# A change to a kernel

A Trainium2 kernel in raw Bass. Each change is traced through the code before it is run; then its result is given, and at the end why.

## The inputs

From the reference program:

~~~python
D_MODEL = 1024
BATCH = 1
SEQ = 256
DEPTH = 1
DEC_BATCH = 1
DEC_SEQ = 1024
PAST_LEN = 128
D_MIX = D_MODEL
POOL_WIDTH = D_MIX // 2
POOL_WINDOWS = (2, 4, 8, 16)
POOL_GROUP = POOL_WIDTH // len(POOL_WINDOWS)
MLSTM_WIDTH = D_MIX - POOL_WIDTH
MLSTM_HEADS = 4
MLSTM_HEAD_DIM = MLSTM_WIDTH // MLSTM_HEADS
CHUNK = 128
N_GATE_COLS = 4 * MLSTM_HEADS
OFF_POOL = 0
OFF_Q = OFF_POOL + POOL_WIDTH
OFF_K = OFF_Q + MLSTM_WIDTH
OFF_V = OFF_K + MLSTM_WIDTH
OFF_O = OFF_V + MLSTM_WIDTH
OFF_G = OFF_O + MLSTM_WIDTH
P_IN = OFF_G + N_GATE_COLS
N_GROUPS = 4
EXPERTS_PER_GROUP = 8
N_EXPERTS = N_GROUPS * EXPERTS_PER_GROUP
TOP_K_INNER = 2
D_EXPERT = D_MODEL // 2
MOE_BLOCK = 128
EPS = 1e-6
kernel_name = "hymba_pool_mlstm_hmoe_encoder"
_drawn_inputs = setup_inputs
def setup_inputs(seed: int = 0) -> dict:
    key = jax.random.key(seed)
    ks = jax.random.split(key, 20)
    f32 = jnp.float32
    nrm = lambda k, shape, s: jax.random.normal(k, shape, f32) * s
    H = MLSTM_HEADS
    i_bias = nrm(ks[6], (DEPTH, 2 * H), 0.1)
    f_bias = jnp.tile(jnp.linspace(3.0, 6.0, H, dtype=f32), 2)[None, :] + nrm(ks[7], (DEPTH, 2 * H), 0.1)
    return {
        "x_prompt": nrm(ks[0], (BATCH, SEQ, D_MODEL), 1.0),
        "x_sample": nrm(ks[1], (DEC_BATCH, DEC_SEQ, D_MODEL), 1.0),
        "norm1_g": 1.0 + nrm(ks[2], (DEPTH, D_MODEL), 0.05),
        "w_in": nrm(ks[3], (DEPTH, D_MODEL, P_IN), D_MODEL ** -0.5),
        "pool_w": nrm(ks[4], (DEPTH, len(POOL_WINDOWS), POOL_GROUP, POOL_GROUP), POOL_GROUP ** -0.5),
        "pool_scale": 1.0 + nrm(ks[5], (DEPTH, POOL_WIDTH), 0.1),
        "gate_b": jnp.concatenate([i_bias, f_bias], axis=-1),
        "head_norm_g": 1.0 + nrm(ks[8], (DEPTH, MLSTM_WIDTH), 0.05),
        "w_out": nrm(ks[9], (DEPTH, D_MIX, D_MODEL), D_MIX ** -0.5),
        "norm2_g": 1.0 + nrm(ks[10], (DEPTH, D_MODEL), 0.05),
        "router_group_w": nrm(ks[11], (DEPTH, D_MODEL, N_GROUPS), D_MODEL ** -0.5),
        "router_group_b": nrm(ks[12], (DEPTH, N_GROUPS), 0.01),
        "router_expert_w": nrm(ks[13], (DEPTH, D_MODEL, N_GROUPS, EXPERTS_PER_GROUP), D_MODEL ** -0.5),
        "router_expert_b": nrm(ks[14], (DEPTH, N_GROUPS, EXPERTS_PER_GROUP), 0.01),
        "expert_w_gate": nrm(ks[15], (DEPTH, N_EXPERTS, D_MODEL, D_EXPERT), D_MODEL ** -0.5),
        "expert_w_up": nrm(ks[16], (DEPTH, N_EXPERTS, D_MODEL, D_EXPERT), D_MODEL ** -0.5),
        "expert_w_down": nrm(ks[17], (DEPTH, N_EXPERTS, D_EXPERT, D_MODEL), D_EXPERT ** -0.5),
        "final_norm_g": 1.0 + nrm(ks[18], (D_MODEL,), 0.05),
    }
def setup_inputs(seed=0):
    import zlib
    import numpy as np
    out = dict(_drawn_inputs(seed))
    spreads = {}
    factors = {'router_group_b': 3.399, 'router_expert_b': 3.554}
    for name, (base, spread) in spreads.items():
        noise = np.random.default_rng([zlib.crc32(name.encode()), seed]).standard_normal(out[name].shape)
        drawn = base * np.exp(spread * noise) if base else spread * noise
        out[name] = __import__('jax').numpy.asarray(drawn.astype(out[name].dtype))
    for name, factor in factors.items():
        out[name] = (out[name] * factor).astype(out[name].dtype)
    return out
~~~

## The kernel

This version passes the check below. Parts that the changes do not touch are left out, as marked.

~~~python
from contextlib import ExitStack
import numpy as np
import concourse.bass as bass
from concourse import mybir
F32 = mybir.dt.float32
F32R = mybir.dt.float32r
BF16 = mybir.dt.bfloat16
I32 = mybir.dt.int32
ALU = mybir.AluOpType
ACT = mybir.ActivationFunctionType
AX = mybir.AxisListType
P = 128
KB = 1024
EPS = 1e-6
MASKED = -1e30
def build(nc, x_prompt, x_sample, norm1_g, w_in, pool_w, pool_scale, gate_b, head_norm_g, w_out,
# ... lines 17 to 20 left out
    T = S0 + S1
    NT = T // P
    C0 = S0 // P
    KD = D // P
    NG = pool_w.shape[1]
    WINDOWS = (2, 4, 8, 16)
    H = head_norm_g.shape[1] // P
# ... lines 28 to 30 left out
    E = GR * EPG
    F = expert_w_gate.shape[3]
    KF = F // P
    NL = GR + E
    CAP = T
    SEGS = [(0, 512), (512, 512), (1024, 256)]
    assert (NT, KD, NG, H, KF, E) == (10, 8, 4, 4, 4, 32) and D == 1024
    xn2_dram = nc.dram_tensor("xn2_scratch", (2 * T, D), F32).ap()
    y_dram = nc.dram_tensor("expert_rows", (2 * T + P, D), F32).ap()
# ... lines 40 to 48 stand in the diff
    top = [base]
    def at(name, off, shape, dt):
        return nc.alloc_sbuf_tensor_at(name, shape, dt, offset=off)
    def const(name, shape, dt=F32):
        size = int(np.prod(shape[1:])) * (2 if dt == BF16 else 4)
        off = top[0]
# ... lines 55 to 79 left out
    ROWS = top[0]
    inter_rows = const("inter_rows", [P, T])
    negm_rows = const("negm_rows", [P, T])
    mixf = at("mixf", ROWS, [P, 2, KD, P], F32)
# ... lines 84 to 100 left out
    Q0 = W0 + 40 * KB
    qT = at("qT", Q0, [P, H, T], F32)
    kT = at("kT", Q0 + 20 * KB, [P, H, T], F32)
# ... lines 104 to 116 left out
    V0 = Q0 + 40 * KB + 4 * NT * H * (P + 1)
    ev = at("ev", V0, [P, 4, 512], F32)
    END = V0 + 8 * KB
    assert END <= nc.sbuf_usable_end, (END, nc.sbuf_usable_end, R0)
    h_fb = at("h_fb", X0, [P, 2, NT, MW], F32)
    wo_hi = at("wo_hi", X0 + 40 * KB, [P, KD, D], F32R)
    state = at("state", X0 + 72 * KB, [P, 2, H, P + 1], F32)
    dn = at("dn", X0 + 77 * KB, [P, 2, H], F32)
    rdn = at("rdn", X0 + 77 * KB + 64, [P, 2, H], F32)
# ... lines 126 to 144 stand in the diff
        c_off[0] += (int(np.prod(shape[1:])) * 4 + 31) // 32 * 32
        return at(name, off, shape, dt)
    mix_hi = [at("mix_hi0", W_ST, [P, KD, P], F32R), cbuf("mix_hi1", [P, KD, P], F32R)]
    mix_lo = [at("mix_lo0", W_ST + 4 * KB, [P, KD, P], F32R), cbuf("mix_lo1", [P, KD, P], F32R)]
# ... lines 149 to 156 left out
    def mbuf(name, shape, dt=F32):
        off = m_off[0]
# ... lines 159 to 179 left out
    psum = nc.alloc_psum_tensor("psum", [P, 8, 512], F32)
# ... lines 181 to 183 left out
    with ctx:
# ... lines 185 to 196 left out
        pads_zero, whi_done, wlo_done, proj_ready, act_took, gates_took, v_took = (
            sem(n) for n in ("pads_zero", "whi_done", "wlo_done", "proj_ready", "act_took", "gates_took", "v_took"))
        pooled, mixer_ready, ev_full = sem("pooled"), sem("mixer_ready"), sem("ev_full")
        g_abs, g_exp, g_ln, rows_ready, turned, dec_ready, cols_done, v_ones, inter_done, rows_out = (
            sem(n) for n in ("g_abs", "g_exp", "g_ln", "rows_ready", "turned", "dec_ready", "cols_done", "v_ones",
                             "inter_done", "rows_out"))
        blk_in = [sem(f"blk_in{i}") for i in range(5)]
        blk_out = [sem(f"blk_out{i}") for i in range(5)]
        masked, kq_ready, wgt_done, s_done = (sem(n) for n in ("masked", "kq_ready", "wgt_done", "s_done"))
        tile_in = [sem(f"tile_in{i}") for i in range(NT)]
        num_ready, kv_ready, rdn_done, state_done, h_done = (
            sem(n) for n in ("num_ready", "kv_ready", "rdn_done", "state_done", "h_done"))
# ... lines 209 to 213 left out
        hsum_done, hss_done, hroot_done, hrecip_done, hn_done, hT_ready, mixf_done, mixhi_done, mixlo_done = (
            sem(n) for n in ("hsum_done", "hss_done", "hroot_done", "hrecip_done", "hn_done", "hT_ready", "mixf_done",
                             "mixhi_done", "mixlo_done"))
# ... lines 217 to 237 left out
        U, G, U_LAST, O, K, Q, VV = 0, NG - 1, NG, NG + 1, NG + 1 + H, NG + 1 + 2 * H, NG + 1 + 3 * H
        NSL = VV + H
        COL = {U: 0, U_LAST: (NG - 1) * P, Q: PW, K: PW + MW, VV: PW + 2 * MW, O: PW + 3 * MW}
# ... lines 241 to 243 left out
        proj, mixer_after = [], {}
        NS = len(SEGS)
# ... lines 246 to 248 left out
        for first, count, kind in ((U_LAST, 1, "u"), (O, H, "o"), (K, H, "k"), (Q, H, "q")):
# ... lines 250 to 253 left out
        NPROJ = len(proj)
# ... lines 255 to 258 left out
        def act_results(n):
            return sum(kind in "ukq" for kind, _, _ in proj[:n])
        def bank_free(eng, n):
# ... lines 262 to 266 left out
            elif m < NPROJ and proj[m][0] == "o":
                eng.wait_ge(ev_full, place["o", proj[m][1] - O, proj[m][2]] + 1)
            elif m < NPROJ:
                eng.wait_ge(act_took, act_results(m + 1))
            else:
                eng.wait_ge(v_took, m - NPROJ + 1)
        ring = []
        for n, (kind, m, s) in enumerate(proj):
# ... lines 275 to 283 left out
        NU = 2 * NT
# ... lines 285 to 290 left out
            return step not in (C0 - 1, NT - 1)
# ... lines 292 to 323 stand in the diff
        def slot_loads(i, b):
# ... lines 325 to 339 left out
        def _(sp):
            def slice_in(m):
                if m >= 2:
                    sp.wait_ge(wlo_done, m - 1)
                if m == G:
                    sp.wait_ge(gate_slot_zero, 1)
                    for blk in range(4):
                        c = GATES + H * blk
                        sp.dma_start(w_st[:, m % 2, :, 32 * blk:32 * blk + H],
                                     w_in[0, :, c:c + H].rearrange("(p k) n -> p k n", k=KD)).then_inc(w_load[m % 2], 16)
                    return
                first = max(x for x in COL if x <= m)
                c = COL[first] + (m - first) * P
                sp.dma_start(w_st[:, m % 2, :, :],
                             w_in[0, :, c:c + P].rearrange("(p k) n -> p k n", k=KD)).then_inc(w_load[m % 2], 16)
            sp.dma_start(x_in[:, 0, :], tokens(0, x_prompt, x_sample)).then_inc(first_load, 16)
            sp.dma_start(g1_b[:, :], norm1_g[0:1, :].broadcast_to([P, D])).then_inc(g1_in, 16)
# ... lines 357 to 367 left out
            ):
                sp.dma_start(dst, src).then_inc(consts_in, 16)
            sp.wait_ge(bias_zero, 1)
            for d in range(2):
                for kind in range(2):
                    c = kind * 2 * H + d * H
                    sp.dma_start(gbias[32 * d:32 * d + H, kind:kind + 1],
                                 gate_b[0:1, c:c + H].rearrange("a h -> h a")).then_inc(consts_in, 16)
            for m in range(2, NSL - 2):
                slice_in(m)
                for kind, after, ready, rows in ((0, K + 1, rows_ready, negm_rows), (1, Q + 2, inter_done, inter_rows)):
                    if m == after:
# ... lines 380 to 388 stand in the diff
                if i == 0:
                    sp.wait_ge(rows_out, 16 * 4 * H // 2)
                    for j in range(4):
# ... lines 392 to 434 stand in the diff
                sp.dma_start(w_st[:, i % 2, :, :].rearrange("p k n -> p (k n)"),
                             w_out[0, i * P:(i + 1) * P, :]).then_inc(wo_load[i % 2], 16)
            def mixer_in(i):
                t = order[i]
# ... lines 439 to 444 left out
            def x_again(i):
                t = order[i]
                if i >= 2:
                    sp.wait_ge(x1_done, i - 1)
# ... lines 449 to 458 stand in the diff
                if i == N_EARLY - 1:
                    for j in range(N_EARLY, N_EARLY + 4):
# ... lines 461 to 484 stand in the diff
            sp.dma_start(g2_b[:, :], norm2_g[0:1, :].broadcast_to([P, D])).then_inc(g2_in, 16)
# ... lines 486 to 489 left out
            def piece_in(piece, src, d2):
                number, slot, _, _ = piece
                wait(sp, elo_done, number - NST + 1)
                dst = e_st[:, slot, :, :]
                sp.dma_start(dst if d2 else dst.rearrange("p a n -> p (a n)"), src).then_inc(e_load[slot], 16)
# ... lines 495 to 542 left out
        def _(pool):
# ... lines 544 to 571 left out
            pool.iota(rowval[:, :, :], pattern=[[T, 2], [P, NT]], base=0, channel_multiplier=1).then_inc(consts_done, 1)
# ... lines 573 to 580 left out
            for i, (kind, c, s) in enumerate(ring):
                a, n = SEGS[s]
                dram = ogate_dram if kind == "o" else pooled_dram
                pool.wait_ge(ev_full, i + 1)
# ... lines 585 to 593 stand in the diff
            def entries_out(i):
                pool.wait_ge(slots_done, i + 1)
                for k in range(2):
                    pool.indirect_dma_start(
                        out=list_dram, out_offset=bass.IndirectOffsetOnAxis(ap=slot_i[:, i, k:k + 1], axis=0),
                        in_=rowval[:, k, order[i]:order[i] + 1], in_offset=None).then_inc(list_out[i % 2], 16)
# ... lines 600 to 611 left out
            def rows_in(i, b):
                wait(pool, ext_ready, i - 1)
                if isinstance(i, int):
                    rows = rows_to[:, i:i + 1]
# ... lines 616 to 653 left out
        def _(pe):
# ... lines 655 to 661 left out
            def x_transposes(t):
# ... lines 663 to 665 left out
                for k in range(KD):
                    last = pe.transpose(psum[:, 4 + 2 * (t % 2) + k // 4, (k % 4) * P:(k % 4 + 1) * P],
                                        xn[:, t % 2, k:D:KD], ident[:, :])
                last.then_inc(xt_ready, 1)
# ... lines 670 to 673 left out
            def mix_pooled(g):
# ... lines 675 to 677 left out
                for s in range(len(SEGS)):
# ... lines 679 to 683 left out
                    parts = [(0, 0, S0), (S0, 1, a + n - S0)] if s == 0 else [(0, 1, n)]
                    for col, seq, m in parts:
                        first = pos[seq] + a + col - (S0 if seq else 0)
                        last = pe.matmul(out[:, col:col + m], wpool[:, g, :], u_ext[:, g, first:first + m],
                                         start=True, stop=True)
                    last.then_inc(mixer_ready, 1)
            def block_scores(i):
                ck, pair = BLOCKS[i]
# ... lines 692 to 698 stand in the diff
                    pe.wait_ge(s_done, i - 3)
                for hh_ in range(2):
                    pe.transpose(psum[:, 4 + i % 4, hh_ * P:(hh_ + 1) * P], kT[:, 2 * pair + hh_, tok], ident[:, :])
                for hh_ in range(2):
                    last = pe.matmul(psum[:, 4 + i % 4, (2 + hh_) * P:(3 + hh_) * P], kT[:, 2 * pair + hh_, tok],
                                     qT[:, 2 * pair + hh_, tok], start=True, stop=True)
                last.then_inc(kq_ready, 1)
            for n, (kind, m, s) in enumerate(proj):
# ... lines 707 to 710 left out
                for k in range(KD):
                    last = product3(psum[:, n % 4, 0:length], (w_hi[:, m % 4, k, :], w_lo[:, m % 4, k, :]),
                                    (xT_hi[:, k, a:a + length], xT_lo[:, k, a:a + length]), k == 0, k == KD - 1)
                last.then_inc(proj_ready, 1)
# ... lines 715 to 720 left out
                if kind == "o" and n + 1 < NPROJ and proj[n + 1][0] == "k":
                    pe.wait_ge(ev_full, place["a", NG - 1, 2] + 1)
# ... lines 723 to 733 left out
            for t in range(NT):
# ... lines 735 to 740 left out
                for k in range(KD):
                    tok = slice(t * P, (t + 1) * P)
                    last = product3(psum[:, n % 4, :], (xT_hi[:, k, tok], xT_lo[:, k, tok]),
                                    (w_hi[:, :, k, :], w_lo[:, :, k, :]), k == 0, k == KD - 1)
                last.then_inc(proj_ready, 1)
            def unit_rows(n):
                step, d, ck = unit(n)
                pe.wait_ge(tile_in[unit_sem(n)], units_signalled(unit_sem(n), n + 1))
                if n >= 2:
                    pe.wait_ge(h_done, n - 1)
                    wait(pe, state_done, states_kept(n - 1))
                for h in range(H):
# ... lines 753 to 755 left out
                    last = pe.matmul(out, unit_part(n, h), v[:, ck, h, :], start=from_zero(step), stop=True)
                last.then_inc(num_ready, 1)
                for h in range(H):
                    keys = unit_part(n, 2 * H + h) if d else kT[:, h, ck * P:(ck + 1) * P]
                    if carries(step):
                        last = pe.matmul(psum[:, 4 * (n % 2) + 2 + h // 2, (h % 2) * (P + 1):(h % 2 + 1) * (P + 1)],
                                         keys, v[:, ck, h, :], start=True, stop=True)
                if carries(step):
                    last.then_inc(kv_ready, 1)
            def h_transposes(i):
                pe.wait_ge(hn_done, i + 1)
# ... lines 767 to 773 stand in the diff
            pe.wait_ge(v_ones, 1)
# ... lines 775 to 785 stand in the diff
                for k in range(first, stop):
                    c = slice(half * 512, (half + 1) * 512)
                    last = product3(psum[:, 2 * (t % 2) + half, :], (mix_hi[t % 2][:, k, :], mix_lo[t % 2][:, k, :]),
                                    (wo_hi[:, k, c], wo_lo[:, k, c]), k == 0, k == KD - 1)
                if half == 1 and stop == KD:
                    last.then_inc(out_ready, 1)
            def x1_transposes(t):
# ... lines 793 to 795 left out
                for k in range(KD):
                    last = pe.transpose(psum[:, 5 + k // 4, (k % 4) * P:(k % 4 + 1) * P], x1[:, order[t], k:D:KD],
                                        ident[:, :])
                last.then_inc(x1T_ready, 1)
            def router(t):
# ... lines 801 to 806 left out
                for k in range(KD):
                    last = pe.matmul(psum[:, 7, 0:NL], x1T[:, k, :], rw[:, k, :], start=(k == 0), stop=(k == KD - 1))
                last.then_inc(logits_ready, 1)
# ... lines 810 to 815 left out
            pe.wait_ge(wolo_done, KD)
# ... lines 817 to 827 stand in the diff
                    x1_transposes(t - 1)
                if t + 2 < NT:
                    h_transposes(t + 2)
                if t < NT:
                    out_rows(t, 1, 0, 3)
# ... lines 833 to 838 left out
            for t in range(NT):
                last = pe.matmul(psum[:, 7, 128:128 + E], onesb[:, :], chosen[:, t, :], start=(t == 0), stop=(t == NT - 1))
            last.then_inc(count_ready, 1)
            def ex_transposes(i, b):
                pe.wait_ge(gx_load[b], slot_loads(i, b))
                wait(pe, exlo_done, i)
                for k in range(KD):
                    last = pe.transpose(psum[:, 2 + k // 4, (k % 4) * P:(k % 4 + 1) * P], gx[:, b, k:D:KD], ident[:, :])
                last.then_inc(ext_ready, 1)
            def gate_up(i, b):
                pe.wait_ge(exlo_done, i + 1)
                wait(pe, h_ready, i)
# ... lines 851 to 894 left out
        def _(act):
# ... lines 896 to 926 left out
            def take(n):
# ... lines 928 to 943 left out
                elif kind == "k":
# ... lines 945 to 948 left out
                    act.activation(kT[:, m - K, a:a + length], src, ACT.Copy, scale=float(P) ** -0.5).then_inc(act_took, 1)
                elif kind == "q":
                    act.activation(qT[:, m - Q, a:a + length], src, ACT.Copy).then_inc(act_took, 1)
# ... lines 952 to 965 left out
            def block_weights(i):
                ck, pair = BLOCKS[i]
                act.wait_ge(masked, i + 1)
# ... lines 969 to 975 stand in the diff
            act.activation(stat[:, 1, 0:1], epsc[:, :], ACT.Sqrt).then_inc(root_done, 1)
# ... lines 977 to 998 left out
            for t in range(NT):
                for i in blocks_with(t):
                    block_weights(i)
                act.wait_ge(proj_ready, NPROJ + t + 1)
                src = psum[:, (NPROJ + t) % 4, :].rearrange("p (h n) -> p h n", h=H)
# ... lines 1004 to 1006 left out
                act.activation(v[:, t, H - 1, 0:P], src[:, 0, :], ACT.Copy).then_inc(v_took, 1)
            def head_squares(i):
                t = order[i]
                act.wait_ge(hsum_done, i + 1)
                for h in range(H):
                    ins = act.activation(h_fb[:, 1, t, h * P:(h + 1) * P], h_fb[:, 0, t, h * P:(h + 1) * P],
                                         ACT.Square, accum_out=hstat[:, 0, i, h:h + 1])
                ins.then_inc(hss_done, 1)
            def head_roots(first, stop):
                act.wait_ge(hss_done, stop)
# ... lines 1017 to 1024 stand in the diff
                                         scale=hstat[:, 1, i, h:h + 1])
                ins.then_inc(hn_done, 1)
            def mix_hi_part(i):
                act.wait_ge(mixf_done, i + 1)
                if i == 0:
                    act.wait_ge(wolo_done, KD)
# ... lines 1031 to 1059 stand in the diff
                if i >= 1:
                    act.wait_ge(x1root_done, i)
                link(act.activation(sq_c[:, :], x1[:, order[i], :], ACT.Square, accum_out=stat[:, 2, i:i + 1]))
                act.activation(stat[:, 3, i:i + 1], stat[:, 2, i:i + 1], ACT.Sqrt, bias=epsc[:, :],
                               scale=1.0 / D).then_inc(x1root_done, 1)
            def x1T_part(i):
                act.wait_ge(x1T_ready, i + 1)
                if i >= 1:
                    act.wait_ge(logits_ready, i)
                for half in range(2):
# ... lines 1070 to 1083 stand in the diff
                    second_root(t - 1)
# ... lines 1085 to 1088 left out
                if t == NT:
# ... lines 1090 to 1099 stand in the diff
            act.activation(rgs[:, :, :], rgs[:, :, :], ACT.Exp)
            act.activation(rd21[:, :], rd21[:, :], ACT.Exp).then_inc(wexp_done, 1)
            def ex_hi_part(i, b):
                act.wait_ge(ext_ready, i + 1)
                for half in range(2):
                    ins = act.activation(ex_hi[:, b, 4 * half:4 * half + 4, :],
# ... lines 1106 to 1111 left out
            def y_half(i, b, whole):
                act.wait_ge(piece_used, whole)
                wait(act, y_out[b], outs_before(i, b))
                act.activation(yo[:, b, 0:512], psum[:, 4, :], ACT.Copy).then_inc(y_left, 1)
            def silu(i):
                act.wait_ge(piece_used, gu_piece(i, 7)[0] + 1)
                wait(act, h_ready, i)
# ... lines 1119 to 1162 left out
        def _(dve):
# ... lines 1164 to 1283 left out
            def block_products(i):
                ck, pair = BLOCKS[i]
                tok = slice(ck * P, (ck + 1) * P)
                st = stage_of(i)
# ... lines 1288 to 1303 stand in the diff
                    if s == 0:
                        dve.wait_ge(xlo_done, NT)
# ... lines 1306 to 1312 stand in the diff
                    block_products(i)
                if kind == "g" and s == NS - 1:
                    dve.wait_ge(gates_took, 3)
                    dve.scalar_tensor_tensor(out=g_e[:, :], in0=g_f[:, :], scalar=-1.0, in1=g_f[:, :],
                                             op0=ALU.mult, op1=ALU.min).then_inc(g_abs, 1)
                    gate_rows()
# ... lines 1319 to 1324 left out
            dve.tensor_tensor(rw[:, :, :], rw[:, :, :], g2_cols[:, :].unsqueeze(2).broadcast_to([P, KD, NL]),
                              ALU.mult).then_inc(rw_done, 1)
            for i in range(N_EARLY, NB):
                block_products(i)
            dve.wait_ge(proj_ready, NPROJ + NT)
            def heads_out(n):
                step, d, ck = unit(n)
# ... lines 1332 to 1354 left out
            def head_sum(i):
                t = order[i]
                dve.wait_ge(h_done, complete_after(t))
                dve.tensor_tensor(h_fb[:, 0, t, :], h_fb[:, 0, t, :], h_fb[:, 1, t, :], ALU.add).then_inc(hsum_done, 1)
            def head_reciprocal(part, first, stop):
                dve.wait_ge(hroot_done, part)
                dve.reciprocal(hstat[:, 1, first:stop, :], hstat[:, 1, first:stop, :]).then_inc(hrecip_done, 1)
            def mix(i):
                b = i % 2
# ... lines 1364 to 1370 stand in the diff
            def mix_lo_part(i):
                b = i % 2
                dve.wait_ge(mixhi_done, i + 1)
                dve.tensor_tensor(mix_lo[b][:, :, :], mixf[:, b, :, :], mix_hi[b][:, :, :].bitcast(F32),
                                  ALU.subtract).then_inc(mixlo_done, 1)
# ... lines 1376 to 1394 stand in the diff
                b, t = i % 2, order[i]
# ... lines 1396 to 1399 left out
            def second_norm(i):
# ... lines 1401 to 1407 left out
                dve.scalar_tensor_tensor(out=xn2[:, b, :], in0=x1[:, t, :], scalar=stat[:, 3, i:i + 1],
                                         in1=g2_b[:, :], op0=ALU.mult, op1=ALU.mult).then_inc(xn2_done, 1)
# ... lines 1410 to 1445 left out
            def list_rows(t):
                dve.wait_ge(rank_ready, t + 1)
                wait(dve, slots_done, t)
                link(dve.scalar_tensor_tensor(out=rank, in0=psum[:, 7, 64:64 + E], scalar=float(E), in1=ebase[:, :],
                                              op0=ALU.mult, op1=ALU.add))
                link(dve.tensor_tensor(prod.rearrange("p (k e) -> p k e", k=2), both.rearrange("p (k e) -> p k e", k=2),
                                       rank.unsqueeze(1).broadcast_to([P, 2, E]), ALU.mult))
                link(dve.tensor_reduce(slot_f, prod.rearrange("p (k e) -> p k e", k=2), AX.X, ALU.add))
                dve.tensor_copy(slot_i[:, t, :], slot_f).then_inc(slots_done, 1)
            def lo_part(piece):
                number, slot, r, _ = piece
                dve.wait_ge(ehi_done, number + 1)
# ... lines 1458 to 1464 stand in the diff
                if t + 1 < NT:
                    mix(t + 1)
# ... lines 1467 to 1470 left out
                if t + 1 < NT:
# ... lines 1472 to 1479 stand in the diff
            link(dve.tensor_scalar(half_steps[0:1, 1:2], rt[0:1, 330:331], -1.0, None, ALU.add))
# ... lines 1481 to 1571 left out
def kernel(**inputs):
# ... lines 1573 to 1578 left out
    for name in _INS:
        a = _np.ascontiguousarray(inputs[name])
        arrays[f"in_{name}_dram"] = a
        args.append(nc.dram_tensor(f"in_{name}_dram", a.shape, _mybir.dt.from_np(a.dtype), kind="ExternalInput").ap())
    for i, name in enumerate(("x_prompt", "x_sample")):
        args.append(nc.dram_tensor(f"out_{i}_dram", inputs[name].shape, _mybir.dt.float32, kind="ExternalOutput").ap())
# ... lines 1585 to 1587 left out
~~~

## The check

Each version is built for the chip and then run in the instruction-level simulator with its race detector on. The run must end, and the outputs must be finite and agree with the reference within bounds. A version can fail by a data race, a semaphore race, a deadlock, NaN or inf, wrong values, a read of memory that it has not written, or a refusal by the build. The simulator fills memory that was never written with NaN and refuses most reads of bytes that still belong to an earlier tile.

## Change 1, to the kernel above

~~~diff
--- before.py
+++ after.py
@@ -40,9 +40,8 @@
     list_dram = nc.dram_tensor("row_lists", (CAP * E, 1), I32).ap()
     pooled_dram = nc.dram_tensor("pooledT", (PW, T), F32).ap()
     ogate_dram = nc.dram_tensor("ogateT", (MW, T), F32).ap()
-    rows_dram = nc.dram_tensor("gate_rows", (8 * (H // 2), T), F32).ap()
-    units_dram = nc.dram_tensor("mlstm_units", (NT, P, 2, 2, H * P), F32).ap()
-    back_keys_dram = nc.dram_tensor("back_keys", (NT, P, H * P), F32).ap()
+    rows_dram = nc.dram_tensor("gate_rows", (NT, H // 2, 4, 2, P), F32).ap()
+    units_dram = nc.dram_tensor("mlstm_units", (NT, H // 2, P, 5, 2, P), F32).ap()
     def tokens(t, a, b):
         return (a[0, t * P:(t + 1) * P, :] if t < C0 else b[0, (t - C0) * P:(t - C0 + 1) * P, :])
     base = (nc.sbuf_base + 63) // 64 * 64
@@ -126,19 +125,21 @@
     wo_lo = at("wo_lo", W0, [P, KD, D], F32R)
     W_ST = W0 + 32 * KB
     ROWS2 = ROWS + 5 * KB
-    stages = [(V0, V0 + 2 * KB, V0 + 4 * KB), (ROWS, ROWS + 2 * KB, ROWS + 4 * KB),
-              (ROWS2, ROWS2 + 2 * KB, ROWS2 + 4 * KB), (W_ST, W_ST + 2 * KB, W_ST + 4 * KB),
-              (V0 + 5 * KB, W_ST + 5 * KB, V0 + 7 * KB)]
-    b_wgt = [at(f"b_wgt{i}", o[0], [P, 2, 2, P], F32) for i, o in enumerate(stages)]
-    b_qi = [at(f"b_qi{i}", o[1], [P, 2, 2, P], F32) for i, o in enumerate(stages)]
-    b_key = [at(f"b_key{i}", o[2], [P, 2, P], F32) for i, o in enumerate(stages)]
+    WGT_F, QI_F, WGT_B, QI_B, KEY_B = range(5)
+    stages = [[(at(f"stage{i}", off, [P, 5, 2, P], F32), 0, 5)] for i, off in enumerate((V0, ROWS, ROWS2, W_ST))]
+    stages.append([(at("stage4a", V0 + 5 * KB, [P, 3, 2, P], F32), 0, 3), (at("stage4b", W_ST + 5 * KB, [P, 2, 2, P], F32), 3, 5)])
+    def stage_part(st, j):
+        tile, first, _ = next(x for x in stages[st] if x[1] <= j < x[2])
+        return tile[:, j - first, :, :]
+    N_FAR = 5
     first_units = at("first_units", X0 + 40 * KB, [P, KD, T], F32)
-    units = [at(f"units{i}", Q0 + 6 * KB * i if i < 3 else V0, [P, 3 * H, P], F32) for i in range(4)]
+    units = [at(f"units{i}", Q0 + 6 * KB * i if i < 3 else V0, [P, H // 2, 6, P], F32) for i in range(4)]
     def unit_part(n, j):
-        if n < 2:
-            t = 2 * n + j // 6
-            return first_units[:, j % 6, t * P:(t + 1) * P]
-        return units[(n - 2) % 4][:, j, :]
+        pair, idx = j % H // 2, 2 * (j // H) + j % 2
+        if n < N_FAR:
+            t = 2 * n + pair
+            return first_units[:, idx, t * P:(t + 1) * P]
+        return units[(n - N_FAR) % 4][:, pair, idx, :]
     c_off = [Q0]
     def cbuf(name, shape, dt=F32):
         off = c_off[0]
@@ -292,32 +293,34 @@
         def states_kept(n):
             return sum(carries(m // 2) for m in range(n))
         def unit_sem(n):
-            return 4 + n if n < 2 else (n - 2) % 4
+            return n if n < N_FAR else N_FAR + (n - N_FAR) % 4
         def unit_signals(n):
-            return 16 * (1 + (n < 2) + n % 2)
+            return 32 if n < N_FAR else 16
         def units_signalled(i, upto=NU):
             return sum(unit_signals(n) for n in range(upto) if unit_sem(n) == i)
         def complete_after(t):
             return 2 * (C0 if t < C0 else max(t, NT - 1 + C0 - t) + 1)
         order = sorted(range(NT), key=complete_after)
-        EARLY = NT - 4
+        def wo_after(n):
+            return (n - N_FAR) // 2 if n >= N_FAR and n % 2 else None
         first_chunks = SEGS[0][1] // P
         chunk_order = list(range(first_chunks)) + [c for s in range(NT) for c in sorted((chunk_of(s, 0), chunk_of(s, 1)))
                                                    if c >= first_chunks]
         BLOCKS = [(c, pair) for c in dict.fromkeys(chunk_order) for pair in range(H // 2)]
         NB = len(BLOCKS)
-        NQ = NPROJ - H * (NS - 1)
-        N_EARLY = H * (NS - 1)
-        assert N_EARLY == 2 * first_chunks and proj[NQ][0] == "q" and proj[NQ][2] == 1
+        NQ = NPROJ - H * NS
+        N_EARLY = 2 * first_chunks
+        block_at = dict(zip([NQ + 2, NQ + 3] + [NQ + H + c for c in range(H)] + [NPROJ - 3, NPROJ - 1], range(N_EARLY)))
+        assert N_EARLY == 8 and proj[NQ][0] == "q" and proj[NQ][2] == 0
         def blocks_after(n):
-            return (n - NQ,) if NQ <= n < NPROJ else ()
+            return (block_at[n],) if n in block_at else ()
         def blocks_with(t):
             spread = [N_EARLY, N_EARLY + 2] + [N_EARLY + 2 + i for i in range(1, NT - 1)] + [NB]
             return range(spread[t], spread[t + 1])
         def stage_of(i):
             return i % 3 if i < N_EARLY else (i - N_EARLY) % 5
-        def stage_uses(i):
-            return sum(stage_of(j) == stage_of(i) for j in range(i))
+        def stage_signals(st, upto):
+            return 16 * len(stages[st]) * sum(stage_of(j) == st for j in range(upto))
         def wait(eng, s, value):
             if not isinstance(value, int) or value >= 1:
                 eng.wait_ge(s, value)
@@ -380,9 +383,9 @@
                         sp.wait_ge(ready, 1)
                         for d in range(2):
                             for pair in range(H // 2):
-                                a = 8 * pair + 4 * kind + 2 * d
                                 r = 32 * d + 2 * pair
-                                sp.dma_start(rows_dram[a:a + 2, :], rows[r:r + 2, :]).then_inc(rows_out, 16)
+                                sp.dma_start(rows_dram[:, pair, 2 * d + kind, :, :].rearrange("c h n -> h c n"),
+                                             rows[r:r + 2, :].rearrange("h (c n) -> h c n", n=P)).then_inc(rows_out, 16)
             def block_in(i):
                 ck, pair = BLOCKS[i]
                 st = stage_of(i)
@@ -392,43 +395,37 @@
                         sp.wait_ge(ev_out[j], 16 * len(ring[j::4]))
                 if st >= 3:
                     sp.wait_ge(wlo_done, NSL)
-                wait(sp, blk_out[st], 48 * stage_uses(i))
+                wait(sp, blk_out[st], stage_signals(st, i))
                 if st == 4:
-                    sp.wait_ge(blk_out[0], 48 * sum(stage_of(j) == 0 for j in range(N_EARLY)))
-                for kind, dst in ((0, b_wgt[st]), (1, b_qi[st])):
-                    a = 8 * pair + 4 * kind
-                    sp.dma_start(dst[:, :, :, :].rearrange("p d h n -> p (d h) n"),
-                                 rows_dram[a:a + 4, ck * P:(ck + 1) * P].unsqueeze(0)
-                                 .broadcast_to([P, 4, P])).then_inc(blk_in[st], 16)
+                    sp.wait_ge(blk_out[0], stage_signals(0, N_EARLY))
+                rows = rows_dram[ck, pair, :, :, :]
+                for tile, first, stop in stages[st]:
+                    n = min(stop, 4) - first
+                    sp.dma_start(tile[:, 0:n, :, :].rearrange("p j h n -> p (j h n)"),
+                                 rows[first:first + n, :, :].rearrange("j h n -> (j h n)").unsqueeze(0)
+                                 .broadcast_to([P, n * 2 * P])).then_inc(blk_in[st], 16)
             def block_out(i):
                 ck, pair = BLOCKS[i]
                 st = stage_of(i)
-                heads = slice(2 * pair * P, (2 * pair + 2) * P)
                 sp.wait_ge(s_done, i + 1)
-                for kind, src in ((0, b_wgt[st]), (1, b_qi[st])):
-                    sp.dma_start(units_dram[ck, :, :, kind, heads],
-                                 src[:, :, :, :].rearrange("p d h n -> p d (h n)")).then_inc(blk_out[st], 16)
-                sp.dma_start(back_keys_dram[ck, :, heads],
-                             b_key[st][:, :, :].rearrange("p h n -> p (h n)")).then_inc(blk_out[st], 16)
+                for tile, first, stop in stages[st]:
+                    sp.dma_start(units_dram[ck, pair, :, first:stop, :, :].rearrange("p j h n -> p (j h n)"),
+                                 tile[:, :, :, :].rearrange("p j h n -> p (j h n)")).then_inc(blk_out[st], 16)
             def unit_load(n):
                 step, d, ck = unit(n)
-                if n >= 6:
+                if n >= N_FAR + 4:
                     sp.wait_ge(num_ready, n - 3)
                     wait(sp, kv_ready, states_kept(n - 3))
-                src = units_dram[ck, :, d, :, :].rearrange("p k (h n) -> p (k h) n", n=P)
-                keys = back_keys_dram[ck].rearrange("p (h n) -> p h n", n=P)
                 arrived = tile_in[unit_sem(n)]
-                if n < 2:
-                    at_tile = [slice((2 * n + x) * P, (2 * n + x + 1) * P) for x in range(2)]
-                    sp.dma_start(first_units[:, 0:6, at_tile[0]], src[:, 0:6, :]).then_inc(arrived, 16)
-                    sp.dma_start(first_units[:, 0:2, at_tile[1]], src[:, 6:8, :]).then_inc(arrived, 16)
-                    if d:
-                        sp.dma_start(first_units[:, 2:6, at_tile[1]], keys).then_inc(arrived, 16)
+                first, stop = (WGT_B, KEY_B + 1) if d else (WGT_F, QI_F + 1)
+                parts = 2 * (stop - first)
+                src = units_dram[ck, :, :, first:stop, :, :].rearrange("b p j h n -> p b (j h) n")
+                if n < N_FAR:
+                    for pair in range(H // 2):
+                        t = 2 * n + pair
+                        sp.dma_start(first_units[:, 0:parts, t * P:(t + 1) * P], src[:, pair, :, :]).then_inc(arrived, 16)
                     return
-                slot = units[(n - 2) % 4]
-                sp.dma_start(slot[:, 0:2 * H, :], src).then_inc(arrived, 16)
-                if d:
-                    sp.dma_start(slot[:, 2 * H:3 * H, :], keys).then_inc(arrived, 16)
+                sp.dma_start(units[(n - N_FAR) % 4][:, :, 0:parts, :], src).then_inc(arrived, 16)
             def wo_in(i):
                 if i >= 2:
                     sp.wait_ge(wolo_done, i - 1)
@@ -449,10 +446,10 @@
                 sp.dma_start(x1[:, t, :], tokens(t, x_prompt, x_sample)).then_inc(xc_in[i % 2], 16)
             for i in range(3):
                 block_in(i)
-            landed = 0
             for i in range(NB):
-                if i in (N_EARLY // 2, N_EARLY // 2 + 1):
-                    slice_in(NSL - 2 + i - N_EARLY // 2)
+                if i == N_EARLY - 1:
+                    for m in (NSL - 2, NSL - 1):
+                        slice_in(m)
                 block_out(i)
                 if i + 2 < N_EARLY and i >= 1:
                     block_in(i + 2)
@@ -461,24 +458,30 @@
                         block_in(j)
                 elif i >= N_EARLY and i + 4 < NB:
                     block_in(i + 4)
-                if i == NB - 4:
-                    sp.wait_ge(proj_ready, NPROJ + 4)
-                    for n in range(2):
+                for n in range(N_FAR - 1):
+                    if i == blocks_with(2 * n + 2)[0]:
+                        if n == 0:
+                            for st in range(3):
+                                sp.wait_ge(blk_out[st], stage_signals(st, N_EARLY))
+                        sp.wait_ge(proj_ready, NPROJ + 2 * n + 2)
                         unit_load(n)
+            sp.wait_ge(proj_ready, NPROJ + NT)
+            unit_load(N_FAR - 1)
             for st in range(5):
-                sp.wait_ge(blk_out[st], 48 * sum(stage_of(j) == st for j in range(NB)))
-            for n in range(2, 6):
+                sp.wait_ge(blk_out[st], stage_signals(st, NB))
+            for n in range(N_FAR, NU):
                 unit_load(n)
-                if n < 4:
-                    wo_in(n - 2)
-            for n in range(6, NU):
-                unit_load(n)
-                if n % 2 and n // 2 - 1 < KD:
-                    wo_in(n // 2 - 1)
-                if n == 14:
+                if N_FAR + 1 <= n < N_FAR + 3:
+                    wo_in(n - N_FAR - 1)
+                i = wo_after(n - 4)
+                if i is not None and 2 + i < KD:
+                    wo_in(2 + i)
+                if n == 13:
                     sp.wait_ge(hss_done, 2)
                     for i in range(2):
                         mixer_in(i)
+            for i in range(2 + wo_after(NU - 5) + 1, KD):
+                wo_in(i)
             sp.wait_ge(h_done, NU)
             sp.wait_ge(state_done, states_kept(NU))
             x_again(0)
@@ -585,9 +588,9 @@
                 pool.dma_start(dram[c * P:(c + 1) * P, a:a + n], ev[:, i % 4, 0:n]).then_inc(ev_out[i % 4], 16)
             pool.wait_ge(list_set, 16)
             for i in range(NB):
-                pool.wait_ge(blk_in[stage_of(i)], 32 * (stage_uses(i) + 1))
+                pool.wait_ge(blk_in[stage_of(i)], stage_signals(stage_of(i), i + 1))
                 for d, sign in enumerate((1, -1)):
-                    logw = b_wgt[stage_of(i)][:, d, :, :]
+                    logw = stage_part(stage_of(i), WGT_B if d else WGT_F)
                     ins = pool.affine_select(out=logw, in_=logw, compare_op=ALU.is_ge, fill=MASKED, base=0,
                                              pattern=[[0, 2], [sign, P]], channel_multiplier=-sign)
                 ins.then_inc(masked, 1)
@@ -692,7 +695,8 @@
                 tok = slice(ck * P, (ck + 1) * P)
                 if i == 0:
                     pe.wait_ge(cols_done, 1)
-                    pe.wait_ge(act_took, act_results(NQ))
+                if i < 2:
+                    pe.wait_ge(act_took, act_results(NQ + 2 * pair + 2))
                 if i == N_EARLY:
                     pe.wait_ge(act_took, act_results(NPROJ))
                 if i >= 4:
@@ -767,7 +771,7 @@
                 if i >= 1:
                     pe.wait_ge(mixf_done, i)
                 for k in range(H):
-                    last = pe.transpose(psum[:, 4 if i else 6, k * P:(k + 1) * P],
+                    last = pe.transpose(psum[:, 4 if i else 2, k * P:(k + 1) * P],
                                         h_fb[:, 0, order[i], k * P:(k + 1) * P], ident[:, :])
                 last.then_inc(hT_ready, 1)
             pe.wait_ge(v_took, NT)
@@ -775,11 +779,11 @@
             pe.wait_ge(s_done, NB)
             for n in range(NU):
                 unit_rows(n)
-                if n == NU - 2:
+                if n == NU - 3:
                     pe.wait_ge(state_done, states_kept(n))
                     h_transposes(0)
             def out_rows(t, half, first=0, stop=KD):
-                if half == 0:
+                if half == 0 and first == 0:
                     pe.wait_ge(mixlo_done, t + 1)
                     if t >= 2:
                         pe.wait_ge(x1_done, t - 1)
@@ -817,11 +821,13 @@
             pe.wait_ge(h_done, NU - 1)
             pe.wait_ge(consts_done, N_CONST)
             for t in range(NT + 1):
-                if t < NT:
-                    out_rows(t, 0)
                 if t == 0:
+                    out_rows(t, 0, 0, 4)
                     pe.wait_ge(h_done, NU)
                     h_transposes(1)
+                    out_rows(t, 0, 4, KD)
+                elif t < NT:
+                    out_rows(t, 0)
                 if t >= 2:
                     ranks(t - 2)
                 if t >= 1:
@@ -969,7 +975,7 @@
                 for d in range(2):
                     for hh_ in range(2):
                         r = d * H + 2 * pair + hh_
-                        wgt = b_wgt[stage_of(i)][:, d, hh_, :]
+                        wgt = stage_part(stage_of(i), WGT_B if d else WGT_F)[:, hh_, :]
                         ins = act.activation(wgt, wgt, ACT.Exp, bias=cols[:, ck, 0, r:r + 1])
                 ins.then_inc(wgt_done, 1)
             act.wait_ge(small_done, 1)
@@ -1017,8 +1023,7 @@
                 act.activation(hstat[:, 1, first:stop, :], hstat[:, 0, first:stop, :], ACT.Sqrt, bias=epsc[:, :],
                                scale=1.0 / P).then_inc(hroot_done, 1)
             def norm_heads(i):
-                if i in (0, 2, EARLY):
-                    act.wait_ge(hrecip_done, 1 + (i >= 2) + (i >= EARLY))
+                act.wait_ge(hrecip_done, max(i, 1))
                 t = order[i]
                 for h in range(H):
                     ins = act.activation(h_fb[:, 0, t, h * P:(h + 1) * P], h_fb[:, 0, t, h * P:(h + 1) * P], ACT.Copy,
@@ -1031,29 +1036,30 @@
                 if i >= 2:
                     act.wait_ge(out_ready, i - 1)
                 act.activation(mix_hi[i % 2][:, :, :], mixf[:, i % 2, :, :], ACT.Copy).then_inc(mixhi_done, 1)
-            squared = 0
             for n in range(NU):
                 step, d, ck = unit(n)
-                while squared < NT and complete_after(order[squared]) + 3 <= n:
-                    head_squares(squared)
-                    squared += 1
-                    if squared == 2:
-                        head_roots(0, 2)
-                if n == 10:
-                    norm_heads(0)
-                    norm_heads(1)
                 act.wait_ge(rdn_done, n + 1)
                 for h in range(H):
                     ins = act.activation(h_fb[:, d, ck, h * P:(h + 1) * P],
                                          psum[:, 4 * (n % 2) + h // 2, (h % 2) * (P + 1):(h % 2) * (P + 1) + P], ACT.Copy,
                                          scale=rdn[:, n % 2, h:h + 1])
                 ins.then_inc(h_done, 1)
-                if n % 2 and n // 2 < KD:
-                    i = n // 2
+                if n == 6:
+                    head_squares(0)
+                elif n == 8:
+                    head_squares(1)
+                elif n == 10:
+                    head_roots(0, 2)
+                elif n in (12, 14):
+                    norm_heads((n - 12) // 2)
+                elif n == NU - 4:
+                    head_squares(2)
+                i = wo_after(n)
+                if i is not None:
                     act.wait_ge(wo_load[i % 2], 16 * (i // 2 + 1))
                     act.activation(wo_hi[:, i, :], w_st[:, i % 2, :, :].rearrange("p k n -> p (k n)"),
                                    ACT.Copy).then_inc(wohi_done, 1)
-                if n == NU - 2:
+                if n == NU - 3:
                     mix_hi_part(0)
             def second_root(i):
                 act.wait_ge(x1_done, i + 1)
@@ -1070,14 +1076,14 @@
                     ins = act.activation(x1T[:, 4 * half:4 * half + 4, :],
                                          psum[:, 5 + half, :].rearrange("p (k n) -> p k n", k=4), ACT.Copy)
                 ins.then_inc(x1T_done, 1)
-            assert squared == EARLY
             def hi_part(piece):
                 number, slot, r, loads = piece
                 act.wait_ge(e_load[slot], 16 * loads)
                 wait(act, piece_used, number - NRG + 1)
                 act.activation(e_hi[:, r, :, :], e_st[:, slot, :, :], ACT.Copy).then_inc(ehi_done, 1)
-            head_roots(2, squared)
-            act.wait_ge(h_done, NU)
+            head_roots(2, 3)
+            head_squares(3)
+            head_roots(3, 4)
             norm_heads(2)
             for t in range(NT + 1):
                 if t >= 1:
@@ -1090,10 +1096,9 @@
                     act.wait_ge(xn2_done, NT)
                     for c in range(6):
                         hi_part(gu_piece(0, c))
-                if t == 0:
-                    for i in range(squared, NT):
-                        head_squares(i)
-                    head_roots(squared, NT)
+                if t + 4 < NT:
+                    head_squares(t + 4)
+                    head_roots(t + 4, t + 5)
                 if t + 3 < NT:
                     norm_heads(t + 3)
             act.wait_ge(chosen_done, NT)
@@ -1288,16 +1293,16 @@
                 heads = slice(2 * pair, 2 * pair + 2)
                 keys = psum[:, 4 + i % 4, 0:2 * P].rearrange("p (h n) -> p h n", h=2)
                 scores = psum[:, 4 + i % 4, 2 * P:4 * P].rearrange("p (h n) -> p h n", h=2)
-                dve.wait_ge(blk_in[st], 32 * (stage_uses(i) + 1))
+                dve.wait_ge(blk_in[st], stage_signals(st, i + 1))
                 dve.wait_ge(kq_ready, i + 1)
-                for d, dst in ((0, kT[:, heads, tok]), (1, b_key[st][:, :, :])):
+                for d, dst in ((0, kT[:, heads, tok]), (1, stage_part(st, KEY_B))):
                     r = d * H + 2 * pair
                     dve.tensor_tensor(dst, keys, cols[:, ck, 2, r:r + 2].unsqueeze(2).broadcast_to([P, 2, P]), ALU.mult)
-                for d in range(2):
-                    dve.tensor_tensor(b_qi[st][:, d, :, :], b_qi[st][:, d, :, :], qT[:, heads, tok], ALU.mult)
+                for part in (QI_F, QI_B):
+                    dve.tensor_tensor(stage_part(st, part), stage_part(st, part), qT[:, heads, tok], ALU.mult)
                 dve.wait_ge(wgt_done, i + 1)
-                for d in range(2):
-                    ins = dve.tensor_tensor(b_wgt[st][:, d, :, :], scores, b_wgt[st][:, d, :, :], ALU.mult)
+                for part in (WGT_F, WGT_B):
+                    ins = dve.tensor_tensor(stage_part(st, part), scores, stage_part(st, part), ALU.mult)
                 ins.then_inc(s_done, 1)
             for n, (kind, m, s) in enumerate(proj):
                 if kind == "g":
@@ -1306,7 +1311,7 @@
                     gates_in(s, n)
                 for m2 in parts_after.get(n, ()):
                     w_part(m2)
-                if n == NQ:
+                if n == NQ + 1:
                     dve.wait_ge(cols_done, 1)
                     dve.memset(v[:, :, :, P:P + 1], 1.0).then_inc(v_ones, 1)
                 for i in blocks_after(n):
@@ -1364,7 +1369,7 @@
                 dve.wait_ge(c_in[b], 32 * (i // 2 + 1))
                 dve.wait_ge(hT_ready, i + 1)
                 for k in range(H):
-                    ins = dve.scalar_tensor_tensor(out=mixf[:, b, NG + k, :], in0=psum[:, 4 if i else 6, k * P:(k + 1) * P],
+                    ins = dve.scalar_tensor_tensor(out=mixf[:, b, NG + k, :], in0=psum[:, 4 if i else 2, k * P:(k + 1) * P],
                                                    scalar=hgain[:, k:k + 1], in1=og[:, b, k, :],
                                                    op0=ALU.mult, op1=ALU.mult)
                 ins.then_inc(mixf_done, 1)
@@ -1376,19 +1381,20 @@
             summed = 0
             for n in range(NU):
                 heads_out(n)
-                if n % 2 and n // 2 < KD:
-                    i = n // 2
+                if n == NU - 3:
+                    mix(0)
+                if n == NU - 2:
+                    mix_lo_part(0)
+                i = wo_after(n)
+                if i is not None:
                     dve.wait_ge(wohi_done, i + 1)
                     dve.tensor_tensor(wo_lo[:, i, :], w_st[:, i % 2, :, :].rearrange("p k n -> p (k n)"),
                                       wo_hi[:, i, :].bitcast(F32), ALU.subtract).then_inc(wolo_done, 1)
                 while summed < NT and complete_after(order[summed]) + 2 <= n:
                     head_sum(summed)
                     summed += 1
-                if n == 9:
+                if n == 11:
                     head_reciprocal(1, 0, 2)
-                if n == NU - 2:
-                    mix(0)
-            mix_lo_part(0)
             for i in range(summed, NT):
                 head_sum(i)
             def residual(i):
@@ -1458,7 +1464,8 @@
                 dve.tensor_tensor(e_lo[:, r, :, :], e_st[:, slot, :, :], e_hi[:, r, :, :].bitcast(F32),
                                   ALU.subtract).then_inc(elo_done, 1)
             dve.wait_ge(consts_done, N_CONST)
-            head_reciprocal(2, 2, EARLY)
+            for i in (2, 3):
+                head_reciprocal(i, i, i + 1)
             for t in range(NT + 1):
                 if t >= 1:
                     residual(t - 1)
@@ -1472,8 +1479,8 @@
                     mix_lo_part(t + 1)
                 if t >= 1:
                     route(t - 1)
-                if t == 0:
-                    head_reciprocal(3, EARLY, NT)
+                if t + 4 < NT:
+                    head_reciprocal(t + 4, t + 4, t + 5)
             list_rows(NT - 1)
             dve.wait_ge(count_ready, 1)
             link(dve.tensor_reduce(rt[0:1, 330:331], psum[0:1, 7, 128:128 + E], AX.X, ALU.max))
~~~

### Trace

1. Inventory in diff order.
 - DRAM scratch: `rows_dram` becomes [NT, 2, 4, 2, P]; `units_dram` becomes [NT, 2, P, 5, 2, P]; `back_keys_dram` goes.
 - Stages: `b_wgt`/`b_qi`/`b_key` become five-part stage tiles through `stage_part`; `N_FAR = 5`; `units` and `unit_part` are re-indexed.
 - Schedule helpers: `unit_sem`, `unit_signals`, `wo_after`, `NQ`, `block_at`, `stage_signals`; `EARLY` goes.
 - SP queue: gate-row stores, `block_in`, `block_out`, `unit_load`, the place of the last two `slice_in`, of `wo_in` and of `mixer_in`.
 - Pool, PE: mask operands; `act_took` waits in `block_scores`; `h_transposes(0)` moves to bank 2 and to n = NU-3; `out_rows(0, 0)` is split.
 - ACT: `norm_heads` waits; head squares, roots and norms at fixed n; `wo_hi` goes by `wo_after`; `mix_hi_part(0)` moves to n = NU-3.
 - DVE: part names, `v_ones` at NQ+1, `mix(0)` at NU-3, `mix_lo_part(0)` at NU-2, `wo_lo` by `wo_after`, single reciprocals.

2. Do the stage bytes fit? [P,5,2,P] fp32 is 5 KB. V0..V0+5K, ROWS, ROWS2 = ROWS+5K and W_ST..+5K are each one stage; 4a is 3 KB at V0+5K, ending at V0+8K = END; 4b is 2 KB at W_ST+5K. There is no overlap. Parts 0 to 3 are wgtF, qiF, wgtB, qiB, and the stores write part `2 * d + kind`, the same numbering. In `block_in`, 4b has first = 3, so n = min(5,4)-3 = 1: qiB only, and the key part is computed by DVE before `block_out` reads it. Every byte read has a writer.

3. Do the stage semaphores count? Stages 0 to 3 move one DMA each way (16); stage 4 moves two (32); `stage_signals` multiplies by `len(stages[st])`. Early uses: stage 0 takes blocks 0, 3, 6 (48), stage 1 takes 1, 4, 7 (48), stage 2 takes 2, 5 (32). `block_in(8)`, `(9)` and `(10)` wait for those totals before later stores on them are issued, so no later increment can fill an early count.

4. Can the unit loads overwrite live data? `blocks_with` spread is [8,10,11,...,18,20], so units 0..3 are issued at i = 11, 13, 15, 17, after `proj_ready` NPROJ+2n+2. They write token columns of tiles 2n and 2n+1, whose v products are then done. Units 0..3 need chunks 0 and 1, unit 4 needs chunk 2, all early blocks whose stores were waited on. Units from 5 on follow every `blk_out`. A slot reused at n = 9 waits `num_ready` ≥ 6, past unit 5. Loads close on these waits.

5. Is q ready for early scores? Block 0 comes after NQ+2 and waits heads 0 and 1 of segment 0; block 1, after NQ+3, waits through NQ+3, heads 0 to 3. Early chunks 0 to 3 are tokens 0..511, which is segment 0. Sufficient. The exact place of the call inside the PE loop is in left-out lines.

6. Could the later `slice_in` of the last two slices starve DVE? They are now issued after `block_out(6)`, which needs block 6 at NPROJ-3. Where `parts_after` puts `w_part(NSL-2)` is left out, so this stays undecided.

7. Does PE's bank 2 transpose collide? After unit 17 PE waits `state_done` for units up to 16, whose kv used banks 2 and 3. Unit 18 is step 9 = NT-1, where `carries` is false, so it writes no kv there. The bank is free.

8. Now the output weight pipeline. `wo_after(n)` is `(n - N_FAR) // 2 if n >= N_FAR and n % 2`. With NU = 20: n = 5→0, 7→1, 9→2, 11→3, 13→4, 15→5, 17→6, 19→7. The removed code took slice n//2 at n = 1,3,...,15, so all eight were finished by 15. SP supplies them: `wo_in(0)` at n = 6, `wo_in(1)` at n = 7, then 2 + wo_after(n-4): n = 9→2, ..., n = 19→7. `wo_in(7)` waits `wolo_done` ≥ 6, reached at DVE's n = 15. The loads themselves proceed.

9. Who waits for all eight? `mix_hi_part` is unchanged up to its i ≥ 2 test: `act.wait_ge(mixf_done, i + 1)`, then `if i == 0: act.wait_ge(wolo_done, KD)` with KD = 8. The call is now under `if n == NU - 3`, that is n = 17. Is `wolo_done` 8 reachable while ACT stands there?
 - ACT at n = 17: copies h, does `wo_hi` slice 6 (`wohi_done` = 7), then enters `mix_hi_part(0)`.
 - `mixf_done` 1 comes: `head_roots(0, 2)` at n = 10, DVE's `head_reciprocal(1, 0, 2)` at 11, `norm_heads(0)` at 12, PE's `h_transposes(0)` after unit 17, DVE's `mix(0)` at 17.
 - DVE at n = 17 then waits `wohi_done` ≥ 7, met, and raises `wolo_done` to 7.
 - The eighth `wolo_done` is DVE's slice 7 at n = 19, behind `dve.wait_ge(wohi_done, 8)`.
 - The eighth `wohi_done` is ACT's slice 7 at its own n = 19, later in ACT's stream than the wait it is standing on.

 So ACT waits for 8, and the 8 waits for an ACT instruction behind it. The Trainium skill states that ScalarE and VectorE queues are strict FIFO, so neither can step round it.

10. A second lock on the same spot: DVE at n = 18 does `mix_lo_part(0)`, waiting `mixhi_done` ≥ 1, which ACT posts only after the blocked wait. DVE therefore never reaches slice 7 either. Could another printed increment of `wolo_done` lift it? The only printed one is DVE's `wo_lo` product, once per slice, with eight slices. None.

11. Remaining places, briefly. `hsum_done` 1 for `head_squares(0)` at ACT's n = 6: complete_after is 4, so DVE sums at n = 6, in time. Single reciprocals: part i waits `hroot_done` i, and `norm_heads(i)` waits `hrecip_done` max(i,1); part 1 covers positions 0 and 1 of `order`, part 2 position 2, and so on. That numbering agrees, but these instructions lie past the stall.

12. Weighing. The stage layout, signal counts and unit slots hold on the printed lines, and no earlier race or illegal operand was found. The `wolo_done` wait at n = 17 fails on every schedule. Step 6 could at most give an earlier stall of the same kind. The forecast is a deadlock among ACT, DVE and the engines behind them near the end of the mLSTM units.

Verdict before the run: it deadlocks (chance of passing: 3 in 100).

### Result

The version deadlocked.

~~~text
DeadlockException: Deadlock detected!
simulate(): machine quiescent with 20 timeline(s) still parked — deadlock:
  core 0 I-1040: parked on SemWait { wait: SyncWait { sync_type: semaphore, id: 196, ant_name: Some("xn2_done"), wait_mode: sem_ge_imm, wait_value: Some(1), wait_reg: None }, receive_overhead_ns: 8 }
  core 0 I-3459: parked on SemWait { wait: SyncWait { sync_type: semaphore, id: 178, ant_name: Some("wolo_done"), wait_mode: sem_ge_imm, wait_value: Some(8), wait_reg: None }, receive_overhead_ns: 12 }
  core 0 I-391: parked on SemWait { wait: SyncWait { sync_type: semaphore, id: 174, ant_name: Some("h_done"), wait_mode: sem_ge_imm, wait_value: Some(20), wait_reg: None }, receive_overhead_ns: 0 }
  core 0 I-5611: parked on SemWait { wait: SyncWait { sync_type: semaphore, id: 178, ant_name: Some("wolo_done"), wait_mode: sem_ge_imm, wait_value: Some(8), wait_reg: None }, receive_overhead_ns: 8 }
[cut]
~~~

## Trying a fix

Steps 9 and 10 found it: in the cut message, I-3459 and I-5611 await `wolo_done` 8, while I-391 is past the loads at `h_done` 20. `wo_after` must place slice 7 by n = 17; n = 16 would cross `head_squares(2)` with `head_sum`.

~~~diff
--- before.py
+++ after.py
@@ -303,5 +303,6 @@
         order = sorted(range(NT), key=complete_after)
         def wo_after(n):
-            return (n - N_FAR) // 2 if n >= N_FAR and n % 2 else None
+            places = [*range(N_FAR, N_FAR + 10, 2), NU - 6, NU - 5, NU - 3]
+            return places.index(n) if n in places else None
         first_chunks = SEGS[0][1] // P
         chunk_order = list(range(first_chunks)) + [c for s in range(NT) for c in sorted((chunk_of(s, 0), chunk_of(s, 1)))
~~~

Slices 0 to 7 now fall at n = 5, 7, 9, 11, 13, 14, 15, 17. Loads 5, 6 and 7 are issued after unit loads 15, 17 and 18, needing `num_ready` 12, 14, 15 and `wolo_done` 4, 5, 6, all reachable. DVE's slice 7 then releases `mix_hi_part(0)`, whose result releases `mix_lo_part(0)`. Load 8 is excluded and the tail range is empty. The risk is a buffer race in left-out lines that the deadlock hid; passing is more likely. Chance of passing: 83 in 100.

The patched version passed the check.

The patched version passed in the simulator and was not run on a chip. That confirms the placing of slice 7 and shows no second fault behind the deadlock. The patch cures the fault; it gives up the even spacing of slices 5 to 7 and keeps the early mix. "n = 16 would cross `head_squares(2)` with `head_sum`" holds for the printed order of ACT and DVE; no run tried it.

## Why change 1 failed

The rule, from the code plus the skill's strict-FIFO queues for ScalarE and VectorE: a wait cannot be met by an increment that needs a later instruction of the waiting engine. Before the change the last slice fell at n = 15 and `mix_hi_part(0)` at n = NU - 2 = 18, so every ACT step that feeds the count preceded the wait, and DVE reached its last slice without needing `mixhi_done`. A chip would hang as well: the increment never comes, whatever the timing (not run).

The trace in hindsight. The forecast was right. Step 9 decided it, on the slice positions of step 8. Step 10 found the second hold at `mixhi_done`, which follows from the code; the printed part of the message does not show it.

Step 7 says too much of "units up to 16, whose kv used banks 2 and 3": only the even units put kv there, and the odd ones used banks 6 and 7. Its conclusion that bank 2 is free holds.

A false remark, step 11: "these instructions lie past the stall". Reciprocal part 1 is at DVE's n = 11 and `norm_heads(0)`, `norm_heads(1)` at ACT's n = 12 and 14, all before 17; only parts from 2 on lie past it.

Steps 5 and 6 touched left-out lines: the PE call site and `parts_after`. The patched version leaves both as they were and passed, which settles their doubts.

To carry over. When a change moves a wait earlier in an engine's loop, or moves a step that feeds its count later, list the iteration of each feeding step. Those on the waiting engine that the count needs must precede the wait; those on another engine must not stand behind a wait that needs a later instruction of the waiting engine.
